# A change to a kernel

A Trainium2 kernel in raw Bass. Each change is traced through the code before it is run; then its result is given, and at the end why.

## The inputs

From the reference program:

~~~python
D_MODEL = 1024
BATCH = 1
SEQ = 256
DEPTH = 1
CHUNK = 64
Q_BLOCK = 128
A_HEADS = 8
A_HEAD_DIM = 64
A_WIDTH = A_HEADS * A_HEAD_DIM
IDX_HEADS = 8
IDX_DIM = 64
IDX_TOPK_MAX = 256
B_HEADS = 4
B_QK_DIM = 64
B_V_DIM = 128
B_QK_WIDTH = B_HEADS * B_QK_DIM
B_WIDTH = B_HEADS * B_V_DIM
MIX_WIDTH = A_WIDTH + B_WIDTH
IN_WIDTH = 3 * A_WIDTH + IDX_HEADS * IDX_DIM + IDX_DIM + IDX_HEADS + 2 * B_QK_WIDTH + 2 * B_WIDTH
REL_BUCKETS = 32
REL_MAX_DIST = 128
N_EXPERTS = 32
TOP_K = 4
D_FF = 1024
SWIGLU_LIMIT = 7.0
SWIGLU_ALPHA = 1.702
ROPE_BASE = 10000.0
RMS_EPS = 1e-5
LN_EPS = 1e-6
kernel_name = "hybrid_dsa_retention_moe_block"
_drawn_inputs = setup_inputs
def setup_inputs(seed: int = 0) -> dict:
    key = jax.random.key(seed)
    ks = jax.random.split(key, 16)
    f32 = jnp.float32
    def nrm(k, shape, scale):
        return jax.random.normal(k, shape, f32) * scale
    return {
        "x": nrm(ks[0], (BATCH, SEQ, D_MODEL), 1.0),
        "norm1_gain": 1.0 + nrm(ks[1], (DEPTH, D_MODEL), 0.02),
        "w_in": nrm(ks[2], (DEPTH, D_MODEL, IN_WIDTH), D_MODEL ** -0.5),
        "rel_bias": nrm(ks[3], (REL_BUCKETS, A_HEADS), 0.5),
        "idx_k_ln_gain": 1.0 + nrm(ks[4], (DEPTH, IDX_DIM), 0.02),
        "idx_k_ln_bias": nrm(ks[5], (DEPTH, IDX_DIM), 0.02),
        "ret_gn_gain": 1.0 + nrm(ks[6], (DEPTH, B_WIDTH), 0.02),
        "w_out": nrm(ks[7], (DEPTH, MIX_WIDTH, D_MODEL), MIX_WIDTH ** -0.5),
        "norm2_gain": 1.0 + nrm(ks[8], (DEPTH, D_MODEL), 0.02),
        "w_router": nrm(ks[9], (DEPTH, D_MODEL, N_EXPERTS), D_MODEL ** -0.5),
        "b_router": nrm(ks[10], (DEPTH, N_EXPERTS), 0.01),
        "w_mlp1": nrm(ks[11], (DEPTH, N_EXPERTS, D_MODEL, 2 * D_FF), D_MODEL ** -0.5),
        "b_mlp1": nrm(ks[12], (DEPTH, N_EXPERTS, 2 * D_FF), 0.01),
        "w_mlp2": nrm(ks[13], (DEPTH, N_EXPERTS, D_FF, D_MODEL), D_FF ** -0.5),
        "b_mlp2": nrm(ks[14], (DEPTH, N_EXPERTS, D_MODEL), 0.01),
        "final_gain": 1.0 + nrm(ks[15], (D_MODEL,), 0.02),
    }
def setup_inputs(seed=0):
    import zlib
    import numpy as np
    out = dict(_drawn_inputs(seed))
    spreads = {}
    factors = {'b_mlp1': 8.0, 'b_mlp2': 8.0, 'final_gain': 2.863}
    for name, (base, spread) in spreads.items():
        noise = np.random.default_rng([zlib.crc32(name.encode()), seed]).standard_normal(out[name].shape)
        drawn = base * np.exp(spread * noise) if base else spread * noise
        out[name] = jnp.asarray(drawn.astype(out[name].dtype))
    for name, factor in factors.items():
        out[name] = (out[name] * factor).astype(out[name].dtype)
    return out
~~~

## The kernel

This version passes the check below. Parts that the changes do not touch are left out, as marked.

~~~python
import numpy as np
import concourse.bass as bass
from concourse import mybir
from contextlib import ExitStack
F32 = mybir.dt.float32
BF16 = mybir.dt.bfloat16
I32 = mybir.dt.int32
ALU = mybir.AluOpType
ACT = mybir.ActivationFunctionType
AX = mybir.AxisListType
P = 128
D = 1024
S = 256
TT = S // P
# ... lines 15 to 19 left out
NE, TOPK, FF = 32, 4, 1024
SLOTS = 64
HALVES = 14
# ... lines 23 to 47 left out
    before = (np.arange(P)[:, None] < np.arange(P)[None, :]).astype(np.float32)
# ... lines 49 to 55 left out
def hybrid_block(nc, x, norm1_gain, w_in, rel_bias, idx_k_ln_gain, idx_k_ln_bias, ret_gn_gain, w_out,
# ... lines 57 to 59 left out
    with ctx:
# ... lines 61 to 64 left out
        w1r = sb("w1r", [P, 16, 2048])
# ... lines 66 to 79 left out
        st = sb("st", [P, 112])
# ... lines 81 to 83 left out
        def carve(region, at, shape):
            n = int(np.prod(shape))
            v = region[:, at:at + n]
# ... lines 87 to 92 left out
        low = w1r[:, 8:12, :].rearrange("p a b -> p (a b)")
        high = w1r[:, 12:16, :].rearrange("p a b -> p (a b)")
        win = [w1r[:, 2 * i:2 * i + 2, :].rearrange("p a (k n) -> p (a k) n", k=4) for i in range(4)]
# ... lines 96 to 134 left out
        before, ones = carve(arena, 3400, [P]), carve(arena, 3528, [P])
# ... lines 136 to 142 left out
        ysb = carve(arena, 3840, [2, 512])
        gT = carve(arena, 4864, [2, S])
        actT = carve(arena, 5376, [4, P])
        gT_last = carve(arena, 768, [2, S])
# ... lines 147 to 149 left out
        fgb = w1r[:, 8, 0:1024]
        res = w1r[:, 9:10, :].rearrange("p a (t d) -> p (a t) d", t=TT)
        ps = ctx.enter_context(nc.psum_tensor("ps", [P, 8, 512], F32))
# ... lines 153 to 184 left out
        w1_in = [sem(f"w1_in{i}") for i in range(8)]
        w2_in = [sem(f"w2_in{i}") for i in range(2)]
        w1_half = [sem(f"w1_half{i}") for i in range(4)]
        w1_early = sem("w1_early")
        w2_last = [sem(f"w2_last{i}") for i in range(6)]
        w1_used = sem("w1_used"); w2_used = sem("w2_used")
# ... lines 191 to 194 left out
        act_tr = sem("act_tr"); actT_sb = sem("actT_sb"); y_sb = sem("y_sb")
        gT_tr = sem("gT_tr"); gT_sb = sem("gT_sb"); scattered = sem("scattered"); added = [sem(f"added{t}") for t in range(TT)]
        shifted = sem("shifted")
        y_dve = sem("y_dve"); part_sum = sem("part_sum"); based = sem("based"); fin_sq = sem("fin_sq"); fin_inv = sem("fin_inv"); fin_root = sem("fin_root"); res_ready = sem("res_ready")
        last_dma = sem("last_dma")
# ... lines 200 to 202 left out
        w1_v = w_mlp1[0].rearrange("e (c p i a) f -> e c i p (a f)", c=2, p=P, i=2)
# ... lines 204 to 208 left out
        def _(sp):
# ... lines 210 to 213 left out
            def load_w1(e, i, pair):
                sp.dma_start(w1r[:, 2 * pair:2 * pair + 2, :].rearrange("p a f -> p (a f)"), w1_v[e, i // 2, i % 2]).then_inc(w1_in[pair], 16)
# ... lines 216 to 231 left out
            sp.dma_start(w1r[:, 6, :], w1_v[0, 1, 1, :, 0:2048]).then_inc(w1_in[3], 16)
            sp.dma_start(w1r[:, 7, :], w1_v[2, 1, 1, :, 2048:4096]).then_inc(w1_in[3], 16)
# ... lines 234 to 260 left out
            sp.dma_start(w1_extra, w1_v[0, 1, 1, :, 2048:4096]).then_inc(w1_in[3], 16)
            def next_half(base, e, par, h):
                sp.wait_ge(w1_used, 8 * base + (8 * (e - 2) + 4 * h + 4))
                at = 8 * par + 4 * h
                sp.dma_start(w1r[:, at:at + 4, :].rearrange("p a f -> p (a f)"), w1_c[e, h]).then_inc(w1_half[2 * par + h], 16)
            def next_w1(base, e, par, pairs=range(4)):
                for i in pairs:
                    sp.wait_ge(w1_used, 8 * base + (8 * (e - 2) + 2 * i + 2))
                    load_w1(e, i, 4 * par + i)
# ... lines 270 to 273 left out
            def last_w2(base):
                for e, at in ((NE - 2, 0), (NE - 1, 4)):
                    sp.wait_ge(w1_used, 8 * base + 8 * (NE - 2) + at + 2)
                    sp.dma_start(w1r[:, at:at + 2, :].rearrange("p a f -> p (a f)"), w2_v[e, 0]).then_inc(w2_last[at // 2], 16)
                    sp.wait_ge(w1_used, 8 * base + 8 * (NE - 2) + at + 4)
                    if at == 0:
                        sp.dma_start(w1r[:, 2:4, :].rearrange("p a f -> p (a f)"), w2_v[e, 1]).then_inc(w2_last[1], 16)
                    else:
                        sp.dma_start(w1r[:, 6, :], w2_v[e, 1, :, 0:2048]).then_inc(w2_last[3], 16)
                        sp.dma_start(w1r[:, 7, 0:1024], w2_v[e, 1, :, 2048:3072]).then_inc(w2_last[4], 16)
                        sp.dma_start(w1r[:, 7, 1024:2048], w2_v[e, 1, :, 3072:4096]).then_inc(w2_last[5], 16)
            def rest_of_sweep(base):
                def ahead(e, x, par):
                    next_w2(base, e)
                    next_half(base, x, par, 0)
                    next_half(base, x, par, 1)
                def between(e, x, par):
# ... lines 291 to 306 stand in the diff
                next_w2(base, 4)
                with sp.Fori(3, 6) as m:
                    between(2 * m - 1, 2 * m + 1, 1)
                    between(2 * m, 2 * m + 2, 0)
                with sp.Fori(6, NE // 2 - 1) as m:
                    ahead(2 * m - 1, 2 * m + 1, 1)
                    ahead(2 * m, 2 * m + 2, 0)
                next_w1(base, NE - 1, 1)
                next_w2(base, NE - 3)
# ... lines 316 to 318 left out
            n = sp.value_load(n_sweeps[0:1, 0:1], min_val=1, max_val=SWEEPS)
            with sp.If(n > 1):
                with sp.Fori(1, n) as r:
                    base = sp.snap(r * NE)
                    sp.wait_ge(w2_used, 4 * base)
                    next_w1(base, 0, 0)
                    next_w2(base, 0)
                    next_w1(base, 1, 1)
                    rest_of_sweep(base)
# ... lines 328 to 339 stand in the diff
            def link(ins):
                chain[0] += 1
                ins.then_inc(pool_chain, 1)
                pool.wait_ge(pool_chain, chain[0])
            for half in (slice(0, 64), slice(64, 128)):
                pool.dma_start(ln_rows[0:1, half], idx_k_ln_gain).then_inc(ln_in, 16)
                pool.dma_start(ln_rows[1:2, half], idx_k_ln_bias).then_inc(ln_in, 16)
            pool.dma_start(onehot[0:32, :], c_onehot).then_inc(rel_in, 16)
            pool.dma_start(relb[0:32, :], rel_bias).then_inc(rel_in, 16)
# ... lines 349 to 355 left out
            for dst, which in ((xcos, 0), (xsin, 1)):
                for tt in range(TT):
                    tab = rot[:, which, tt:tt + 1, :].to_broadcast((P, 16, 32))
                    link(nc.gpsimd.tensor_tensor(dst[:, tt, :].rearrange("p (g n) -> p g n", n=32), raw[:, tt], tab, ALU.mult))
# ... lines 360 to 376 left out
        def _(act):
# ... lines 378 to 496 left out
            def sigmoid(base, e):
                act.wait_ge(glu_ready, base + e + 1)
                if not (isinstance(e, int) and e == 0 and isinstance(base, int)):
# ... lines 500 to 504 left out
            def take_y(base, e, par):
                act.wait_ge(w2_used, 4 * base + 4 * (e + 1))
                lo = 64 * par
                nc.scalar.activation(ysb[lo:lo + 64, 0, :], ps[lo:lo + 64, 4, :], ACT.Copy)
                hi = 64 - lo
                nc.scalar.activation(ysb[hi:hi + 64, 1, :], ps[hi:hi + 64, 5, :], ACT.Copy).then_inc(y_sb, 1)
            def take_y_half(base, e, par, bank=4):
                act.wait_ge(w2_used, 4 * base + 4 * (e + 1))
                lo = 64 * par
                nc.scalar.activation(ysb[lo:lo + 64, 0, :], ps[lo:lo + 64, bank, :], ACT.Copy).then_inc(y_sb, 1)
# ... lines 515 to 517 left out
            def take_gT(half_base, m, to=gT):
                act.wait_ge(gT_tr, half_base + m + 1)
                nc.scalar.activation(to, ps[:, 6, :].rearrange("p (a n) -> p a n", a=2), ACT.Copy).then_inc(gT_sb, 1)
            def step(base, hb, m, par, first=False, last=False):
                e = 2 * m + par
                if not (first and par == 0):
                    sigmoid(base, e - 1)
                take_hg(base, e + 1)
                if not (first and par == 0):
# ... lines 527 to 529 left out
                if not (first and par == 0) and not last:
                    take_y(base, e - 1, 1 - par)
            def final(base, hb):
                sigmoid(base, NE - 2)
                take_act(base, NE - 2, actT_30)
                take_gT(hb, NE // 2 - 1, gT_last)
# ... lines 536 to 541 left out
            def sweep(base, hb, start=False):
                if not start:
                    take_hg(base, 0)
                step(base, hb, 0, 0, first=True)
                if start:
                    take_gateT()
                step(base, hb, 0, 1, first=True)
                with act.Fori(1, NE // 2 - 1) as m:
                    step(base, hb, m, 0)
                    step(base, hb, m, 1)
                step(base, hb, NE // 2 - 1, 0, last=True)
                final(base, hb)
            sweep(0, 0, start=True)
            act.wait_ge(sweeps_ready, 1)
            n = act.value_load(n_sweeps[0:1, 0:1], min_val=1, max_val=SWEEPS)
            with act.If(n > 1):
                with act.Fori(1, n) as r:
                    sweep(act.snap(r * NE), act.snap(r * (NE // 2)))
            def root(t):
                act.wait_ge(fin_sq, t + 1)
                nc.scalar.activation(st[:, 4 + t:5 + t], st[:, t:t + 1], ACT.Sqrt, scale=1.0 / D, bias=spare[:, 2:3]).then_inc(fin_root, 1)
            act.wait_ge(part_sum, 3 * n)
            nc.scalar.activation(arena[:, 2304:3328], ps[:, 0:2, :].rearrange("p b n -> p (b n)"), ACT.Square,
# ... lines 565 to 575 stand in the diff
            v = nc.vector
            chain = [0]
            def link(ins):
                chain[0] += 1
                ins.then_inc(dve_chain, 1)
                dve.wait_ge(dve_chain, chain[0])
            v.memset(spare[:, 1:2], 1.0).then_inc(one_ready, 1)
            v.memset(zeros, 0.0).then_inc(zeros_ready, 1)
            v.memset(spare[:, 2:3], RMS_EPS).then_inc(eps_ready, 1)
# ... lines 585 to 588 left out
            for g in range(4):
                t, k = g // 2, 4 * (g % 2)
                dve.wait_ge(xt_done, g + 1)
                v.tensor_tensor(hT[:, k:k + 4, P * t:P * t + P], ps[:, 4 + g, :].rearrange("p (k n) -> p k n", k=4),
                                cols[:, k:k + 4].rearrange("p (k a) -> p k a", a=1).to_broadcast((P, 4, P)),
                                ALU.mult).then_inc(hT_ready, 1)
# ... lines 595 to 597 left out
            link(v.tensor_scalar(st[:, 96:98], st[:, 6:8], -1.0, None, ALU.mult))
            link(v.tensor_scalar(st[:, 98:100], st[:, 6:8], DH ** -0.5, None, ALU.mult))
            for t in range(TT):
                ins = v.tensor_scalar(diag[:, t, :], ident, st[:, 6 + t:7 + t], None, ALU.mult)
# ... lines 602 to 611 left out
            for t in range(TT):
                v.tensor_scalar(kin[:, t, :].rearrange("p (a n) -> p a n", a=2),
                                kiw[:, t, 0:64].rearrange("p (a n) -> p a n", a=1).to_broadcast((P, 2, 64)),
                                mv[:, t, 0:1], st[:, 30 + t:31 + t], ALU.subtract, ALU.mult).then_inc(kin_ready, 1)
            for t in range(TT):
                link(v.tensor_scalar(kiw[:, t, 64:72], kiw[:, t, 64:72], st[:, 6 + t:7 + t], IDX_SCALE, ALU.mult, ALU.mult))
# ... lines 618 to 622 left out
            v.tensor_scalar(kiT, ps[:, 4, 0:S], cols[:, LNG:LNG + 1], cols[:, LNB:LNB + 1], ALU.mult, ALU.add).then_inc(kiT_sb, 1)
            for h in range(AH):
                dve.wait_ge(idx_relu, h // 2 + 1)
                hot = relu[:, (h // 2) % 2, h % 2, :]
                for t, (a, b) in enumerate(((0, P), (P, KW))):
                    w = kiw[:, t, 64 + h:65 + h]
                    if h == 0:
                        ins = v.tensor_scalar(score[:, a:b], hot[:, a:b], w, None, ALU.mult)
                    else:
                        ins = v.scalar_tensor_tensor(score[:, a:b], hot[:, a:b], w, score[:, a:b], ALU.mult, ALU.add)
# ... lines 633 to 648 left out
            v.tensor_scalar(left[:, 0:P], left[:, 0:P], -3.2e38, MASKED, ALU.is_gt, ALU.mult).then_inc(mask_ready, 1)
            v.tensor_scalar(left[:, P:KW], left[:, P:KW], -3.2e38, MASKED, ALU.is_gt, ALU.mult).then_inc(mask_ready, 1)
# ... lines 651 to 656 left out
            for e in range(2):
                ins = v.tensor_scalar(sel_z[:, e, :], pick[0:96, e:e + 1].to_broadcast((96, SLOTS)), 1.0, None, ALU.mult)
            ins.then_inc(late_consts, 1)
            for t in range(TT):
# ... lines 661 to 663 left out
                v.scalar_tensor_tensor(gb[:, t, :], ps[:, t, :], st[:, 6 + t:7 + t], gb[:, t, :], ALU.mult, ALU.mult).then_inc(g_silu, 1)
            dve.wait_ge(dec_in, 16)
            for h in range(BH):
                dve.wait_ge(ret_s, h // 2 + 1)
                v.tensor_tensor(sT[:, h, :], ps[:, 4 + h, 0:KW], dec[:, h, :], ALU.mult).then_inc(sT_sb, 1)
# ... lines 669 to 680 left out
            for t in range(TT):
                for h in range(BH):
                    j = 4 * t + h
                    ins = v.tensor_scalar(yb[:, t, BV * h:BV * h + BV], ps[:, 4 + t, BV * h:BV * h + BV], gm[:, j, 0:1],
                                          st[:, 80 + j:81 + j], ALU.subtract, ALU.mult)
                link(ins)
                v.tensor_tensor(yb[:, t, :], yb[:, t, :], gb[:, t, :], ALU.mult).then_inc(yb_ready, 1)
            dve.wait_ge(proj_done, 7)
            dve.wait_ge(row_sb, 1)
            for b in range(2):
                v.tensor_tensor(kaT[:, 2 * b:2 * b + 2, :], ps[:, b, :].rearrange("p (g n) -> p g n", g=2),
                                rstd_row.rearrange("p (a n) -> p a n", a=1).to_broadcast((P, 2, S)), ALU.mult).then_inc(ka_sb, 1)
            for b in range(2):
                dve.wait_ge(ob_tr, b + 1)
                v.tensor_tensor(mixT[:, 4 + 2 * b:6 + 2 * b, :], ps[:, 6 + b, :].rearrange("p (k n) -> p k n", k=2),
                                cols[:, GN + 2 * b:GN + 2 * b + 2].rearrange("p (k a) -> p k a", a=1).to_broadcast((P, 2, S)),
                                ALU.mult).then_inc(mixB_sb, 1)
            for h in range(AH):
                dve.wait_ge(log_mm, h // 2 + 1)
                dve.wait_ge(L_ready, h // 2 + 1)
                v.scalar_tensor_tensor(L[:, h, 0:P], ps[:, 4 + h % 4, 0:P], st[:, 98:99], L[:, h, 0:P], ALU.mult, ALU.add)
                v.scalar_tensor_tensor(L[:, h, P:KW], ps[:, 4 + h % 4, P:KW], st[:, 99:100], L[:, h, P:KW], ALU.mult, ALU.add).then_inc(log_sb, 1)
# ... lines 703 to 705 left out
                v.tensor_scalar(st[:, 16 + 2 * h:18 + 2 * h], st[:, 16 + 2 * h:18 + 2 * h], -1.0, None, ALU.mult).then_inc(nmax_ready, 1)
            for h in range(AH):
                dve.wait_ge(exp_done, h + 1)
                link(v.reciprocal(st[:, 48 + 2 * h:50 + 2 * h], st[:, 32 + 2 * h:34 + 2 * h]))
                v.tensor_scalar(L[:, h, 0:P], L[:, h, 0:P], st[:, 48 + 2 * h:49 + 2 * h], None, ALU.mult)
                v.tensor_scalar(L[:, h, P:KW], L[:, h, P:KW], st[:, 49 + 2 * h:50 + 2 * h], None, ALU.mult).then_inc(p_norm, 1)
# ... lines 712 to 726 left out
            def half2(t):
                dve.wait_ge(squared, 3 + 2 * t)
                v.tensor_scalar(st[:, 104 + t:105 + t], st[:, 100 + 2 * t:101 + 2 * t], 1.0 / D, RMS_EPS, ALU.mult, ALU.add).then_inc(first_half, 1)
# ... lines 730 to 735 left out
            def choose(t):
                dve.wait_ge(route_mm, t + 1)
                dve.wait_ge(norm2_ready, t + 1)
                link(v.scalar_tensor_tensor(lg[:, t, 0:NE], ps[:, 6 - 3 * t, 0:NE], st[:, 6 + t:7 + t], br[:, :], ALU.mult, ALU.add))
# ... lines 740 to 743 left out
                v.tensor_scalar(st[:, 8 + t:9 + t], top8[:, t, 0:1], -1.0, None, ALU.mult).then_inc(top_ready, 1)
            def place(t, mm_done, count):
                dve.wait_ge(mm_done, count)
                link(v.scalar_tensor_tensor(rank[:, t, :], ps[:, 6, 64 + NE * t:64 + NE * t + NE], FAR, chosen[:, t, :], ALU.add, ALU.mult))
                v.tensor_scalar(onehotP[:, 0, t, :], slotn, rank[:, t, 0:1], st[:, 6 + t:7 + t],
                                ALU.is_equal, ALU.mult).then_inc(first_pick, 1)
            dve.wait_ge(wr_in, 16)
            v.tensor_tensor(wr, wr, cols[:, G2:G2 + KD].rearrange("p (k a) -> p k a", a=1).to_broadcast((P, KD, NE)),
                            ALU.mult).then_inc(wr_ready, 1)
# ... lines 753 to 770 left out
            def gates():
                for t in range(TT):
                    dve.wait_ge(ex_done, t + 1)
                    link(v.reciprocal(st[:, 20 + t:21 + t], st[:, 10 + t:11 + t]))
                    v.scalar_tensor_tensor(gate[:, t, :], ex[:, t, :], st[:, 20 + t:21 + t], chosen[:, t, :], ALU.mult, ALU.mult).then_inc(gates_ready, 1)
# ... lines 776 to 783 left out
            def one_hot(base, e, par, free=True):
                if free:
                    dve.wait_ge(hg_tr, base + e - 1)
                    dve.wait_ge(w1_used, 8 * base + 8 * (e - 1))
                if not (isinstance(e, int) and e == 1 and isinstance(base, int)):
                    v.tensor_scalar(sel_z[:, par, :], pick[0:96, bass.ds(e, 1)].to_broadcast((96, SLOTS)), 1.0, None, ALU.mult)
                for t in range(TT):
                    ins = v.tensor_scalar(onehotP[:, par, t, :], slotn, rank[:, t, bass.ds(e, 1)], st[:, 6 + t:7 + t],
                                          ALU.is_equal, ALU.mult)
                ins.then_inc(p_ready, 1)
            def take_hgT(base, e, par):
                dve.wait_ge(hg_tr, base + e + 1)
                v.tensor_tensor(hgT[:, par].rearrange("p j (c n) -> p (j c) n", c=2), ps[:, 7, :].rearrange("p (b n) -> p b n", b=8),
                                cols[:, GQ:GQ + 8].rearrange("p (b a) -> p b a", a=1).to_broadcast((P, 8, SLOTS)),
                                ALU.mult).then_inc(hgT_sb, 1)
            def take_first_hgT():
                for i in range(2):
                    dve.wait_ge((first_made, hg_tr)[i], 2 - i)
                    ins = v.tensor_tensor(hgT[:, 0, 2 * i:2 * i + 2].rearrange("p j (c n) -> p (j c) n", c=2),
                                          ps[:, 7 - i, 256 * i:256 * i + 256].rearrange("p (b n) -> p b n", b=4),
                                          cols[:, GQ + 4 * i:GQ + 4 * i + 4].rearrange("p (b a) -> p b a", a=1).to_broadcast((P, 4, SLOTS)),
                                          ALU.mult)
                    ins.then_inc((hgT_part, hgT_sb)[i], 1)
            def gated_one_hot(base, hb, e, m, par, free=True):
                if par == 0 and free:
                    dve.wait_ge(gT_tr, hb + m)
                for t in range(TT):
                    for which in range(2):
                        at = 64 * (par ^ which)
                        ins = v.tensor_scalar(gated[:, t, which, at:at + 64], slotn, rank[:, t, bass.ds(e, 1)],
                                              gate[:, t, bass.ds(e, 1)], ALU.is_equal, ALU.mult)
                ins.then_inc(gated_ready, 1)
            def swiglu(base, e, zb, free=True, lin=lin):
                z = ps[:, zb:zb + 2, :].rearrange("p b n -> p (b n)").rearrange("p (q j a) -> p q j a", j=4, a=2)
                dve.wait_ge(w1_used, 8 * base + 8 * (e + 1))
                g3, l3 = (w.rearrange("p (j q) -> p q j", j=4) for w in (glu, lin))
                if free:
# ... lines 821 to 824 left out
                v.scalar_tensor_tensor(lin, lin, 1.0, glu, ALU.add, ALU.mult).then_inc(prod_ready, 1)
                dve.wait_ge(prod_ready, base + e + 1)
                dve.wait_ge(sig_ready, base + e + 1)
                v.tensor_tensor(lin, lin, sig, ALU.mult).then_inc(act_ready, 1)
            def add_back(hb, j, t):
                for c in range(2):
                    sl = acc[:, t, 512 * c:512 * c + 512]
                    if c == 0:
                        dve.wait_ge(scattered, 2 * hb + 2 * j + t + 1)
                    ins = v.tensor_tensor(sl, ps[:, 4 + c, :], sl, ALU.add)
                ins.then_inc(added[t], 1)
            def step(base, hb, m, par, first=False):
                e = 2 * m + par
                one_hot(base, e + 1, 1 - par, free=not (first and par == 0))
                if not (first and par == 0):
                    swiglu(base, e - 1, 2 * (1 - par), free=not (first and par == 1))
                if par == 1 and not first:
                    add_back(hb, m - 1, 0)
                take_hgT(base, e + 1, 1 - par)
                if par == 1 and not first:
                    add_back(hb, m - 1, 1)
                if par == 1:
                    gated_one_hot(base, hb, e + 1, m + 1, 0)
                else:
                    gated_one_hot(base, hb, e + 1, m, 1)
            def take_y_half(base, e, par, bank=4):
                dve.wait_ge(w2_used, 4 * base + 4 * (e + 1))
                hi = 64 - 64 * par
                v.tensor_copy(ysb[hi:hi + 64, 1, :], ps[hi:hi + 64, bank + 1, :]).then_inc(y_dve, 1)
            def base_sum(rb, t):
                dve.wait_ge(part_sum, 3 * rb + t + 1)
                v.tensor_copy(ps[:, 2 * t:2 * t + 2, :].rearrange("p b n -> p (b n)"), acc[:, t, :]).then_inc(based, 1)
            def final(base, rb):
                swiglu(base, NE - 2, 0)
                base_sum(rb, 0)
                swiglu(base, NE - 1, 2, free=False, lin=lin_last)
                take_y_half(base, NE - 3, 1)
                base_sum(rb, 1)
                take_y_half(base, NE - 2, 0)
                take_y_half(base, NE - 1, 1, bank=6)
            def restore(r):
                dve.wait_ge(scattered, r * NE)
                for t in range(TT):
                    v.tensor_copy(acc[:, t, :], ps[:, 2 * t:2 * t + 2, :].rearrange("p b n -> p (b n)")).then_inc(added[t], 2)
            def sweep(base, hb, rb, start=False):
                if start:
                    gates()
                    dve.wait_ge(late_consts, 1)
                else:
                    one_hot(base, 0, 0, free=False)
# ... lines 875 to 878 left out
                step(base, hb, 0, 0, first=True)
                if start:
                    count_sweeps()
                gated_one_hot(base, hb, 0, 0, 0, free=False)
                step(base, hb, 0, 1, first=True)
# ... lines 884 to 887 left out
                final(base, rb)
            sweep(0, 0, 0, start=True)
            dve.wait_ge(sweeps_ready, 1)
            n = dve.value_load(n_sweeps[0:1, 0:1], min_val=1, max_val=SWEEPS)
            with dve.If(n > 1):
                with dve.Fori(1, n) as r:
                    v.tensor_scalar(rank[:, :, :], rank[:, :, :], -float(SLOTS), None, ALU.add).then_inc(shifted, 1)
                    dve.wait_ge(shifted, r)
                    restore(r)
                    sweep(dve.snap(r * NE), dve.snap(r * (NE // 2)), r)
# ... lines 898 to 915 stand in the diff
            pe.wait_ge(zeros_ready, 1)
            for i in range(5):
                mm(ps[:, 0, 0:S], zeros[:, 0:P], zeros, start=True, stop=True)
            pe.wait_ge(small_in, 16)
            for t in range(TT):
                pe.wait_ge(x_in[t], 16)
                for g in range(2):
                    for k in range(4):
# ... lines 924 to 928 left out
            def one_tile(w, bank, n, t):
                for k in range(KD):
                    ins = mm(ps[:, bank + t, 0:n], hT[:, k, P * t:P * t + P], w[:, k, 0:n], start=(k == 0), stop=(k == KD - 1))
# ... lines 932 to 936 left out
            def by_head(w, bank):
                for g in range(4):
                    for k in range(KD):
                        ins = mm(ps[:, bank + g // 2, S * (g % 2):S * (g % 2) + S], w[:, k, P * g:P * g + P], hT[:, k, :],
# ... lines 941 to 953 left out
            mm(ps[0:AH, 5, 0:REL], relb[0:32, :], onehot[0:32, :], start=True, stop=True)
# ... lines 955 to 961 left out
            halves = (slice(0, 64), slice(64, 128))
            def index_scores(j):
# ... lines 964 to 971 left out
                for i, rows in enumerate(halves):
                    mm(ps[:, b + i, 0:P], qiT[rows, j, 0:P], kiT[rows, 0:P], start=True, stop=True)
                for i, rows in enumerate(halves):
                    ins = mm(ps[:, b + i, P:KW], qiT[rows, j, P:S], kiT[rows, :], start=True, stop=True)
# ... lines 976 to 978 left out
            for t in range(TT):
                for k in range(KD):
                    ins = mm(ps[:, t, :], hT[:, k, P * t:P * t + P], win[C_QKB][:, k, :], start=(k == 0), stop=(k == KD - 1))
# ... lines 982 to 987 left out
            for which in range(2):
                for g in range(2):
                    for t in range(TT):
                        at = 256 * which + 128 * g
                        ins = nc.tensor.transpose(ps[:, 4 + which, S * g + P * t:S * g + P * t + P], qkb[:, t, at:at + 128], ident)
                ins.then_inc(qkbT_tr, 1)
            pe.wait_ge(diag_ready, 1)
            mm(ps[:, 6, 0:S], ones_early, diag.rearrange("p t n -> p (t n)"), start=True, stop=True).then_inc(row_mm, 1)
# ... lines 996 to 999 left out
            for g in range(2):
                for i, rows in enumerate(halves):
                    mm(ps[:, 4 + 2 * g + i, 0:S], kbT[rows, g, 0:P], qbT[rows, g, :], start=True, stop=True)
                for i, rows in enumerate(halves):
                    ins = mm(ps[:, 4 + 2 * g + i, S:KW], kbT[rows, g, P:S], qbT[rows, g, P:S], start=True, stop=True)
# ... lines 1005 to 1008 left out
            for h in range(BH):
                ins = mm(ps[:, 4, BV * h:BV * h + BV], sT[:, h, 0:P], vb[:, 0, BV * h:BV * h + BV], start=True, stop=True)
            ins.then_inc(ret_y, 1)
            for h in range(BH):
                mm(ps[:, 5, BV * h:BV * h + BV], sT[:, h, P:S], vb[:, 0, BV * h:BV * h + BV], start=True, stop=False)
                ins = mm(ps[:, 5, BV * h:BV * h + BV], sT[:, h, S:KW], vb[:, 1, BV * h:BV * h + BV], start=False, stop=True)
# ... lines 1015 to 1023 left out
            def logits(j):
# ... lines 1025 to 1031 left out
                for i, rows in enumerate(halves):
                    mm(ps[:, b + i, 0:P], qaT[rows, j, 0:P], kaT[rows, j, 0:P], start=True, stop=True)
                for i, rows in enumerate(halves):
                    ins = mm(ps[:, b + i, P:KW], qaT[rows, j, P:S], kaT[rows, j, :], start=True, stop=True)
# ... lines 1036 to 1039 left out
            for t in range(TT):
                for k in range(KD):
                    ins = mm(ps[:, 2 + t, :], hT[:, k, P * t:P * t + P], win[C_VA % 4][:, k, :], start=(k == 0), stop=(k == KD - 1))
# ... lines 1043 to 1046 left out
            for t in range(TT):
                if t == 1:
                    pe.wait_ge(va_sb, 2)
                for c in range(2):
                    for k in range(4, 8):
                        ins = mm(ps[:, 2 * t + c, :], mixT[:, k, P * t:P * t + P], wout[:, k, 512 * c:512 * c + 512], start=(k == 4), stop=False)
            ins.then_inc(half_mm, 1)
            def values(g):
# ... lines 1055 to 1058 left out
                for i, rows in enumerate(halves):
                    h = 2 * g + i
                    mm(ps[rows, 6 + g % 2, 0:S], va[:, 0, DH * h:DH * h + DH], pT[:, h % 4, 0:S], start=True, stop=False)
                for i, rows in enumerate(halves):
                    h = 2 * g + i
                    ins = mm(ps[rows, 6 + g % 2, P:S], va[:, 1, DH * h:DH * h + DH], pT[:, h % 4, S:KW], start=False, stop=True)
# ... lines 1065 to 1078 left out
            def project(t, c, ks=range(4)):
                for k in ks:
                    ins = mm(ps[:, 2 * t + c, :], mixT[:, k, P * t:P * t + P], wout[:, k, 512 * c:512 * c + 512], start=False, stop=(k == 3))
# ... lines 1082 to 1090 left out
            def route(t):
                for k in range(KD):
# ... lines 1093 to 1096 left out
                    ins = mm(ps[:, 6 - 3 * t, 0:NE], x2T[:, k, P * t:P * t + P], wr[:, k, :], start=(k == 0), stop=(k == KD - 1))
                ins.then_inc(route_mm, 1)
            def gather_first(t):
# ... lines 1100 to 1102 left out
                for c in range(2):
                    ins = mm(ps[64 * c:64 * c + 64, 4, :], onehotP[:, 0, t, :],
# ... lines 1105 to 1107 left out
            def z_bias(base, e, par, free=True):
                if free:
                    pe.wait_ge(z_read, base + e - 1)
                for n in range(2):
                    for c in range(2):
                        at = 1024 * c + 512 * n
                        mm(ps[64 * c:64 * c + 64, 2 * par + n, :], sel_z[:, par, :], bias3[:, at:at + 512], start=True, stop=False)
# ... lines 1115 to 1126 left out
            mm(ps[:, 6, 64:64 + NE], before, chosen[:, 0, :], start=True, stop=True).then_inc(rank_mm, 1)
            x2_T(1, 1)
            route(1)
            mm(ps[:, 6, 64 + NE:64 + 2 * NE], ones, chosen[:, 0, :], start=True, stop=False)
            gather_first(0)
            pe.wait_ge(chosen_ready, 2)
            mm(ps[:, 6, 64 + NE:64 + 2 * NE], before, chosen[:, 1, :], start=False, stop=True).then_inc(rank_mm, 1)
            pe.wait_ge(bias_part, 3)
            pe.wait_ge(late_consts, 2)
            z_bias(0, 0, 0, free=False)
            gather_first(1).then_inc(first_made, 1)
            mm(ps[:, 5, 0:NE], ones, chosen[:, 0, :], start=True, stop=False)
            mm(ps[:, 5, 0:NE], ones, chosen[:, 1, :], start=False, stop=True).then_inc(count_mm, 1)
# ... lines 1140 to 1144 left out
            def gather(base, e, par):
                pe.wait_ge(p_ready, base + e)
                for t in range(TT):
                    for c in range(2):
                        ins = mm(ps[64 * c:64 * c + 64, 6, :], onehotP[:, par, t, :],
                                 h2[:, t, :].rearrange("p (j c q) -> p c j q", j=4, c=2)[:, c],
                                 start=(t == 0), stop=(t == TT - 1))
                ins.then_inc(gathered, 1)
            def gather_T(base, e):
                pe.wait_ge(hg_sb, base + e)
                for j in range(4):
                    ins = nc.tensor.transpose(ps[:, 7, P * j:P * j + P], hg[:, P * j:P * j + P], ident)
                ins.then_inc(hg_tr, 1)
            def z_rows(base, lap, k, par, halves, early=None, row=None):
                if halves and k % 4 == 0:
                    pe.wait_ge(w1_half[2 * par + k // 4], 16 * lap)
                if not halves and k % 2 == 0:
                    pe.wait_ge(w1_in[4 * par + k // 2], 16 * lap + (32 if par == 0 and k == 6 else 0))
                if early is not None:
                    pe.wait_ge(w1_early, 16 * early)
                for n in range(2):
                    for c in range(2):
                        at = 1024 * c + 512 * n
                        ins = mm(ps[64 * c:64 * c + 64, 2 * par + n, :], hgT[:, par, k % 4, 64 * (k // 4):64 * (k // 4) + 64],
                                 (w1r[:, 8 * par + k, :] if row is None else row)[:, at:at + 512], start=False, stop=(k == 7))
                ins.then_inc(w1_used, 1)
# ... lines 1171 to 1176 left out
            def hgT_until(e):
                return min(e + 3, NE) if isinstance(e, int) else e + 3
            def down(base, wb, e, par, free=True, ks=range(8)):
                pe.wait_ge(actT_sb, base + e + 1)
                if free:
                    pe.wait_ge(y_sb, base + e)
                for k in ks:
                    if k % 4 == 0:
                        pe.wait_ge(w2_in[k // 4], 16 * wb + 16 * (e + 1))
                    for c in range(2):
                        at = 64 * (par ^ c)
                        col = 1024 * (k % 2) + 512 * c
                        ins = mm(ps[at:at + 64, 4 + c, :], actT[:, k % 4, 64 * (k // 4):64 * (k // 4) + 64],
# ... lines 1190 to 1192 left out
            def down_late(par, row, act, ks, landed, hb, bank=4):
                for k in ks:
                    if k in landed:
                        pe.wait_ge(w2_last[landed[k]], hb + 16)
                    for c in range(2):
                        at = 64 * (par ^ c)
                        col = 1024 * (k % 2) + 512 * c
                        ins = mm(ps[at:at + 64, bank + c, :], act[:, k % 4, 64 * (k // 4):64 * (k // 4) + 64],
                                 w1r[:, row + k // 2, col:col + 512], start=(k == 0), stop=(k == 7))
                    if k % 2 == 1:
                        ins.then_inc(w2_used, 1)
            def gate_T():
                pe.wait_ge(gates_ready, TT)
                for i in range(4):
                    ins = mm(ps[32 * i:32 * i + 32, 4, 0:P], gate[:, i // 2, :], ident, start=True, stop=True)
                ins.then_inc(first_made, 1)
            def scatter(base, hb, j, t):
                if t == 0:
                    pe.wait_ge(y_sb, base + 2 * j + 2)
# ... lines 1212 to 1214 left out
                with_bias = isinstance(base, int) and isinstance(j, int) and j == 0
                if with_bias:
                    pe.wait_ge(b2_in, 64)
                    pe.wait_ge(first_copied, 3)
                    for c in range(2):
                        at = 64 * t + 32 * c
                        mm(ps[:, 4 + c, :], gateT[at:at + 32, :], b2f[at:at + 32, :], start=True, stop=False)
                for c in range(2):
                    ins = mm(ps[:, 4 + c, :], gT[:, c, P * t:P * t + P], ysb[:, c, :], start=not with_bias, stop=True)
                ins.then_inc(scattered, 1)
            def open_sum(t):
# ... lines 1226 to 1234 stand in the diff
                pe.wait_ge(hg_sb, base + (NE - 1 if isinstance(j, int) and j == NE // 2 - 1 else 2 * j + 2))
                for which in range(2):
                    for t in range(TT):
                        ins = nc.tensor.transpose(ps[:, 6, S * which + P * t:S * which + P * t + P], gated[:, t, which, :], ident)
                ins.then_inc(gT_tr, 1)
            def step(base, hb, wb, rb, m, par, first=False, last=False):
                e = 2 * m + par
                halves = not (isinstance(m, int) and m < 2)
                if halves:
                    lap = rb * (HALVES - par) + m - 1
                else:
                    lap = rb * (2 + par) + m + 1
                head = first and par == 0
# ... lines 1248 to 1257 stand in the diff
                if not head:
                    gather(base, e + 1, 1 - par)
                if head and isinstance(base, int):
                    pe.wait_ge(hgT_sb, base + e + 1)
                z_rows(base, lap, 2, par, halves)
# ... lines 1263 to 1275 stand in the diff
                if not head:
                    act_T(base, e - 1)
# ... lines 1278 to 1284 stand in the diff
                    if first and isinstance(base, int):
                        pe.wait_ge(first_copied, 3)
                    down(base, wb, e - 1, 1 - par, free=not (first and par == 1))
            def final(base, hb, wb, rb):
                e, lap = NE - 1, rb * 3 + 3
                pe.wait_ge(hgT_sb, base + e + 1)
                z_bias(base, e, 1)
                for k in range(4):
                    z_rows(base, lap, k, 1, False)
                pe.wait_ge(z_read, base + e)
                open_sum(0)
                for k in range(4, 6):
                    z_rows(base, lap, k, 1, False)
                act_T(base, e - 1)
# ... lines 1299 to 1324 stand in the diff
                    pe.wait_ge(added[1], hb)
                    gather(base, 0, 0)
                    gather_T(base, 0)
                step(base, hb, wb, rb, 0, 0, first=True)
                if start:
                    gate_T()
                step(base, hb, wb, rb, 0, 1, first=True)
                step(base, hb, wb, rb, 1, 0)
                step(base, hb, wb, rb, 1, 1)
                with pe.Fori(2, NE // 2 - 1) as m:
                    step(base, hb, wb, rb, m, 0)
                    step(base, hb, wb, rb, m, 1)
                step(base, hb, wb, rb, NE // 2 - 1, 0, last=True)
                final(base, hb, wb, rb)
# ... lines 1339 to 1360 left out
~~~

## The check

Each version is built for the chip and then run in the instruction-level simulator with its race detector on. The run must end, and the outputs must be finite and agree with the reference within bounds. A version can fail by a data race, a semaphore race, a deadlock, NaN or inf, wrong values, a read of memory that it has not written, or a refusal by the build. The simulator fills memory that was never written with NaN and refuses most reads of bytes that still belong to an earlier tile.

## Change 1, to the kernel above

~~~diff
--- before.py
+++ after.py
@@ -291,16 +291,19 @@
                     next_half(base, x, par, 0)
                     next_w2(base, e)
                     next_half(base, x, par, 1)
-                for k in range(4):
-                    sp.wait_ge(w1_used, 8 * base + k + 1)
-                    sp.dma_start(w1r[:, k, :], w1_v[2, 0, k // 2, :, 2048 * (k % 2):2048 * (k % 2) + 2048]).then_inc((w1_early, w1_in[k // 2])[k % 2], 16)
+                def by_row(e, par, rows):
+                    for k in rows:
+                        pair = 4 * par + k // 2
+                        sp.wait_ge(w1_used, 8 * base + 8 * (e - 2) + k + 1)
+                        sp.dma_start(w1r[:, 8 * par + k, :], w1_v[e, k // 4, k // 2 % 2, :, 2048 * (k % 2):2048 * (k % 2) + 2048]).then_inc((w1_early, w1_in[pair])[k % 2], 16)
+                by_row(2, 0, range(6))
                 if isinstance(base, int):
-                    next_w1(base, 2, 0, range(2, 3))
                     sp.wait_ge(w1_used, 7)
                     sp.dma_start(w1r[:, 6, :], w1_v[2, 1, 1, :, 0:2048]).then_inc(w1_in[3], 16)
                 else:
-                    next_w1(base, 2, 0, range(2, 4))
-                next_w1(base, 3, 1)
+                    next_w1(base, 2, 0, range(3, 4))
+                by_row(3, 1, range(2))
+                next_w1(base, 3, 1, range(1, 4))
                 ahead(1, 4, 0)
                 ahead(2, 5, 1)
                 ahead(3, 6, 0)
@@ -328,12 +331,13 @@
             sp.wait_ge(w1_used, n * (8 * NE))
             sp.dma_start(fgb, final_gain.rearrange("(a d) -> a d", a=1).to_broadcast((P, D))).then_inc(last_dma, 16)
             out_v = out[0].rearrange("(t p) d -> p t d", p=P)
-            for i, (t, c) in enumerate(((0, 0), (0, 1), (1, 0))):
-                sp.wait_ge(res_ready, i + 1)
-                sp.dma_start(out_v[:, t, 512 * c:512 * c + 512], res[:, t, 512 * c:512 * c + 512]).then_inc(last_dma, 16)
+            sp.wait_ge(res_ready, 1)
+            sp.dma_start(out_v[:, 0], res[:, 0, :]).then_inc(last_dma, 16)
+            sp.wait_ge(res_ready, 2)
+            sp.dma_start(out_v[:, 1, 0:512], res[:, 1, 0:512]).then_inc(last_dma, 16)
             sp.wait_ge(fin_root, 3)
             sp.dma_start(out_v[:, 1, 512:1024], res[:, 1, 512:1024]).then_inc(last_dma, 16)
-            sp.wait_ge(last_dma, 80)
+            sp.wait_ge(last_dma, 64)
         @block.gpsimd
         def _(pool):
             chain = [0]
@@ -565,11 +569,10 @@
                                  accum_out=st[:, 0:1]).then_inc(fin_sq, 1)
             root(0)
             act.wait_ge(scattered, n * NE)
-            act.wait_ge(fin_inv, 1)
             nc.scalar.activation(arena[:, 2304:3328], ps[:, 2:4, :].rearrange("p b n -> p (b n)"), ACT.Square,
                                  accum_out=st[:, 1:2]).then_inc(fin_sq, 1)
             root(1)
-            act.wait_ge(fin_inv, 3)
+            act.wait_ge(fin_inv, 4)
             nc.scalar.activation(res[:, 1, 512:1024], res[:, 1, 512:1024], ACT.Copy, scale=st[:, 7:8]).then_inc(fin_root, 1)
         @block.vector
         def _(dve):
@@ -898,18 +901,16 @@
             def inverse(t):
                 dve.wait_ge(fin_root, t + 1)
                 v.reciprocal(st[:, 6 + t:7 + t], st[:, 4 + t:5 + t]).then_inc(fin_inv, 1)
-                dve.wait_ge(fin_inv, t + 2)
-            def result(t, c):
-                v.scalar_tensor_tensor(res[:, t, 512 * c:512 * c + 512], ps[:, 2 * t + c, :], st[:, 6 + t:7 + t],
-                                       fgb[:, 512 * c:512 * c + 512], ALU.mult, ALU.mult).then_inc(res_ready, 1)
+                dve.wait_ge(fin_inv, t + 3)
             dve.wait_ge(last_dma, 16)
+            dve.wait_ge(part_sum, 3 * n)
+            v.tensor_tensor(res[:, 0, :], ps[:, 0:2, :].rearrange("p b n -> p (b n)"), fgb, ALU.mult).then_inc(fin_inv, 1)
             dve.wait_ge(scattered, n * NE)
             v.tensor_tensor(res[:, 1, 512:1024], ps[:, 3, :], fgb[:, 512:1024], ALU.mult).then_inc(fin_inv, 1)
             inverse(0)
-            result(0, 0)
-            result(0, 1)
+            v.tensor_scalar(res[:, 0, :], res[:, 0, :], st[:, 6:7], None, ALU.mult).then_inc(res_ready, 1)
             inverse(1)
-            result(1, 0)
+            v.scalar_tensor_tensor(res[:, 1, 0:512], ps[:, 2, :], st[:, 7:8], fgb[:, 0:512], ALU.mult, ALU.mult).then_inc(res_ready, 1)
         @block.tensor
         def _(pe):
             mm = nc.tensor.matmul
@@ -1226,9 +1227,13 @@
                 for c in range(2):
                     ins = mm(ps[:, 2 * t + c, :], bias3[:, 0:P], bias3[:, 0:512], start=True, stop=False)
                 ins.then_inc(part_sum, 1)
-            def add_pair(t, gates, stop=False):
+            def add_pair(t, gates):
                 for c in range(2):
-                    ins = mm(ps[:, 2 * t + c, :], gates[:, c, P * t:P * t + P], ysb[:, c, :], start=False, stop=stop)
+                    mm(ps[:, 2 * t + c, :], gates[:, c, P * t:P * t + P], ysb[:, c, :], start=False, stop=False)
+            def add_expert(t, par, gates, stop=False):
+                for c in range(2):
+                    at = 64 * (par ^ c)
+                    ins = mm(ps[:, 2 * t + c, :], gates[at:at + 64, c, P * t:P * t + P], ysb[at:at + 64, c, :], start=False, stop=stop)
                 return ins
             def gates_T(base, hb, j):
                 pe.wait_ge(gated_ready, base + 2 * j + 2)
@@ -1248,10 +1253,9 @@
                 if head and isinstance(base, int):
                     pe.wait_ge(hgT_part, 1)
                 else:
+                    z_bias(base, e, par, free=not first)
                     pe.wait_ge(hgT_sb, base + e + 1)
-                if not (first and par == 0 and isinstance(base, int)):
-                    z_bias(base, e, par, free=not first)
-                z_rows(base, lap, 0, par, halves, early=2 * rb + 2 if isinstance(m, int) and (m, par) == (1, 0) else None)
+                z_rows(base, lap, 0, par, halves, early=4 * rb + 4 if isinstance(m, int) and (m, par) == (1, 0) else None)
                 z_rows(base, lap, 1, par, halves)
                 if par == 0 and not first:
                     pe.wait_ge(gT_sb, hb + m)
@@ -1263,13 +1267,9 @@
                 if par == 1 and not first:
                     scatter(base, hb, m - 1, 0)
                 z_rows(base, lap, 3, par, halves)
-                if head:
-                    gather(base, e + 1, 1 - par)
-                else:
+                if not head:
                     gather_T(base, e + 1)
                 z_rows(base, lap, 4, par, halves)
-                if head:
-                    gather_T(base, e + 1)
                 if par == 1 and not first:
                     scatter(base, hb, m - 1, 1)
                 z_rows(base, lap, 5, par, halves)
@@ -1278,7 +1278,11 @@
                 z_rows(base, lap, 6, par, halves)
                 if par == 1:
                     gates_T(base, hb, m)
+                if head:
+                    gather(base, e + 1, 1 - par)
                 z_rows(base, lap, 7, par, halves, row=w1_extra if head and isinstance(base, int) else None)
+                if head:
+                    gather_T(base, e + 1)
                 if not head and not last:
                     if par == 1 and not first:
                         pe.wait_ge(added[1], hb + m)
@@ -1299,26 +1303,32 @@
                 gates_T(base, hb, NE // 2 - 1)
                 for k in range(6, 8):
                     z_rows(base, lap, k, 1, False)
+                pe.wait_ge(based, 2 * rb + 1)
+                pe.wait_ge(y_sb, base + e - 2)
+                add_expert(0, 0, gT)
                 down(base, wb, e - 2, 1, ks=range(4))
                 pe.wait_ge(z_read, base + e + 1)
                 open_sum(1)
                 down(base, wb, e - 2, 1, ks=range(4, 8))
                 pe.wait_ge(actT_sb, base + e)
                 act_T(base, e, lin_last)
-                pe.wait_ge(based, 2 * rb + 1)
                 pe.wait_ge(y_sb, base + e - 1)
                 pe.wait_ge(y_dve, 3 * rb + 1)
-                add_pair(0, gT)
+                add_expert(0, 1, gT)
                 pe.wait_ge(based, 2 * rb + 2)
                 add_pair(1, gT)
                 down_late(0, 0, actT_30, range(8), {0: 0, 4: 1}, hb)
                 pe.wait_ge(actT_sb, base + e + 1)
                 down_late(1, 4, actT_last, range(8), {0: 2, 4: 3, 6: 4, 7: 5}, hb, bank=6)
                 pe.wait_ge(gT_sb, hb + NE // 2)
+                pe.wait_ge(y_sb, base + e)
+                pe.wait_ge(y_dve, 3 * rb + 2)
+                for t in range(TT):
+                    add_expert(t, 0, gT_last)
                 pe.wait_ge(y_sb, base + e + 1)
                 pe.wait_ge(y_dve, 3 * rb + 3)
-                add_pair(0, gT_last, stop=True).then_inc(part_sum, 1)
-                add_pair(1, gT_last, stop=True).then_inc(scattered, 4)
+                add_expert(0, 1, gT_last, stop=True).then_inc(part_sum, 1)
+                add_expert(1, 1, gT_last, stop=True).then_inc(scattered, 4)
             def sweep(base, hb, wb, rb, start=False):
                 if not start:
                     pe.wait_ge(added[0], hb)
~~~

### Trace

1. Hunks in the diff's order.
   - SP `by_row`: `w1r` rows 0..5 for expert 2, rows 8 and 9 for expert 3; `w1_early`, `w1_in[0..2]`, `w1_in[4]`.
   - SP tail: three output DMAs instead of four; `res_ready`, `last_dma`.
   - ACT tail: `fin_inv` wait of 1 removed, wait of 3 becomes 4; PSUM banks 0..3.
   - DVE tail: `res[:, 0, :]` formed from banks 0:2 behind `part_sum`; `fin_inv` renumbered.
   - PE `add_expert`: 64-row contractions into banks 0..3.
   - PE `step`: `z_bias` ahead of the `hgT_sb` wait; `early` is `4 * rb + 4`; the head's `gather` and `gather_T` move to k=6 and k=7.
   - PE `final`: adds per expert; `y_sb`, `y_dve`, `based`, `part_sum`, `scattered`.

2. SP rows. For e=2, k=0..5 the waits are `w1_used` >= 1..6, each the increment of the `z_rows` that read that row. The source index `[e, k // 4, k // 2 % 2]` with offset `2048 * (k % 2)` matches `load_w1`. Even rows 0, 2, 4 give `w1_early` 48; odd rows bring `w1_in[0..2]` to 32. Then row 6 waits for 7. For e=3, rows 0 and 1 wait for 9 and 10, fill `w1r` 8 and 9, and bring `w1_early` to 64 and `w1_in[4]` to 32. Pairs 1..3 follow at 12, 14, 16.

3. Can PE's wait be met too early, or never? At (m,par)=(1,0), `early=4` asks for 64, the sum of all four DMAs, so no partial mixture meets it. The latest slot wait among them is `w1_used` >= 10, and PE has reached 16. Lap is 2, so `w1_in[0..2]` >= 32 is met. `w1_in[3]` asks 32+32=64: three initial DMAs plus row 6 give 64. With rb=1, `w1_early` totals 128 = 16*8, and `next_w1(base, 2, 0, range(3, 4))` supplies `w1_in[3]` 96 = 16*4+32. Expert 3's row 0 is covered by the same wait, earlier on PE's queue. Closed.

4. `z_bias` before `hgT_sb`. Is `sel_z` written? `one_hot(e)` writes it before `p_ready`, and `gather(e)` waited on that in the preceding step; in the start sweep expert 1's copy comes from `late_consts`, which PE waited for. Are the banks free? For ordinary e, `z_read` >= base+e-1 is kept. For expert 1 in the start sweep, PE has passed `p_ready` 1 in `gather(1)` and `hg_sb` 1 in `gather_T(1)`, behind earlier DVE and ACT instructions. For a repeated sweep the waits `added[0], hb` and `added[1], hb` cover `restore`: 14 add-backs plus 2 is 16 per sweep. Closed.

5. Head moves. `gather(1)` writes bank 6, whose upper half `take_first_hgT` reads; PE waits `hgT_sb` >= 1 before row 2, so the later gather is safe. `one_hot(1)` has `free=False` and so does not depend on rows 6 or 7. `gather_T(1)` still follows `gather(1)`, and DVE takes hgT only after it. No cycle.

6. `add_expert` operands. `gated` places an expert at `64 * (par ^ which)`, and `ysb` holds it at the same rows for half c, so `at = 64 * (par ^ c)` selects matching halves. Start partitions 0 and 64 are legal row tiles. Could two row tiles write one bank together? The final sequence is b0/row0, b1/row64, b2/row0, b3/row64, then b0/row64, b1/row0, b2/row64, b3/row0. Adjacent entries use different banks, and a bank's two writes are four matmuls apart. The tensor page states that matmuls start and finish in order.

7. `final`, e=31. `add_expert(0, 0, gT)` uses expert 28: `y_sb` >= base+29, written whole by ACT's `take_y`. `gT` for pair 14 was waited for in step m=15. `based` >= 2*rb+1 needs only `open_sum(0)` and DVE past `swiglu(30)`, which `act_T(30)` already required. No deadlock. Expert 29 uses `y_dve` 3*rb+1; expert 30 uses `y_sb` base+31 and `y_dve` 3*rb+2; expert 31 uses +32 and +3. Expert 31 writes `ysb` rows disjoint from expert 30's reads. `part_sum` stays 3 per sweep and `scattered` is 28+4=32. The stop flags fall on the last adds. Closed.

8. Output tail counts. `last_dma` is 16 + 3*16 = 64. `res_ready` 1 guards `res[:, 0]`, 2 guards `res[:, 1, 0:512]`, `fin_root` 3 guards the rest. `fin_inv`: product 0 gives 1, product 1 gives 2, reciprocals 3 and 4; `inverse` waits 3 and 4. ACT's wait for 4 covers both `st[:, 7:8]` and the scaled half. Writing row 9 of `w1r` is behind `last_dma` 16, hence behind SP's `w1_used` wait. Values agree.

9. PSUM readers in the tail. What orders ACT and DVE on banks 0 and 1? ACT does `act.wait_ge(part_sum, 3 * n)` then reads `ps[:, 0:2, :]` for Square. DVE now does `dve.wait_ge(part_sum, 3 * n)` then `v.tensor_tensor(res[:, 0, :], ps[:, 0:2, :]...`. Both leave on the same increment; the only other DVE condition is `last_dma` 16, for a DMA released once all z rows were used, so probably already met. Each streams 1024 elements from bank 0 into bank 1 over all partitions. Before the change DVE read banks 0 and 1 only after `inverse(0)`, hence after ACT's `fin_root` 1.

10. Banks 2 and 3. ACT waits `scattered, n * NE` and squares `ps[:, 2:4, :]`; DVE waits the same and reads `ps[:, 3, :]`. The deleted `act.wait_ge(fin_inv, 1)` put DVE's bank 3 read first. That wait carried no data ACT used, as Square writes `arena` and `st[:, 1:2]`; bank separation is what it supplied. Bank 2's later DVE read still follows `inverse(1)` and `fin_root` 2.

11. Is a read beside a read a fault? The Trainium skill's PSUM page says two different engines among TensorE, ScalarE and VectorE on one bank and quadrant at once collide, reads against reads included, with wrong data returned. By plain byte-overlap rules two reads would not race, so the outcome depends on bank conflicts being checked.

12. Weighing. SP rows, PE counts, the split adds and the output semaphores all close. The open item is the unordered ACT and DVE reads of banks 0 and 1, met first, then of bank 3. The forecast is a PSUM bank conflict, with reserve for a detector that ignores pairs of reads.

Verdict before the run: it fails with a data race (chance of passing: 38 in 100).

### Result

The version failed with a data race.

~~~text
PsumBankConflict: PSUM bank conflict (core 0): PE WRITE(ps) and the earlier PE WRITE(ps) both use PSUM bank 0, partitions 0-31, and nothing orders them: the earlier instruction is PE instruction #2567 and engine PE is only synchronized with PE instructions through #2566. PSUM collision: two Tensor Engine matmuls from different row tiles (stationary operands at SBUF partitions 0 and 64, tiling mode 64x128) write the same PSUM bank quadrant (partitions 0-127 and 0-127) without ordering. The PE array runs different row tiles of one tiling mode concurrently; on trn2 this is NRT error 1004 (PSUM_COLLISION) at 4 or more fp32 columns per matmul and silently wrong sums at 1-2 columns.
Prior Instruction I-3384 :  PE Matmult wait:S[y_dve]>=2 out=[dt.float32@ps_set:[[4096, 128], [1, 512]]] in=[dt.float32@arena_set+3840:[[5888, 64], [1, 512]], dt.float32@arena_set+768:[[5888, 64], [1, 128]]] start_tensor_calc=False stop_tensor_calc=False tile_size=(64, 128) tile_position=(0, 0) 
Current Instruction I-3390 :  PE Matmult wait:S[y_dve]>=3 out=[dt.float32@ps_set:[[4096, 128], [1, 512]]] in=[dt.float32@arena_set+380672:[[5888, 64], [1, 512]], dt.float32@arena_set+377600:[[5888, 64], [1, 128]]] start_tensor_calc=False stop_tensor_calc=True tile_size=(64, 128) tile_position=(64, 0) 
~~~

## Trying a fix

I-3384 is the bank 0 matmul of `add_expert(0, 0, gT_last)`, row tile 0. I-3390 is that of `add_expert(0, 1, gT_last, stop=True)`, row tile 64. Its wait `y_dve` >= 3 needs only `down_late`, issued before I-3384, so nothing PE waited for follows #2567. The change's split of a 128-row add brought this; queue order does not separate row tiles. Banks 1, 2 and 3 repeat it. The `gT` adds are separated: `y_sb` >= base+e-1 follows a later `down`. A completion increment on the last expert 30 add, waited for by PE, orders all banks and keeps the split; `part_sum` can carry it, becoming four per sweep. Steps 9 and 10 found a like gap between ACT and DVE: `fin_sq` must precede the first product, and `fin_inv` 2 the second Square.

~~~diff
--- before.py
+++ after.py
@@ -565,9 +565,10 @@
                 act.wait_ge(fin_sq, t + 1)
                 nc.scalar.activation(st[:, 4 + t:5 + t], st[:, t:t + 1], ACT.Sqrt, scale=1.0 / D, bias=spare[:, 2:3]).then_inc(fin_root, 1)
-            act.wait_ge(part_sum, 3 * n)
+            act.wait_ge(part_sum, 4 * n)
             nc.scalar.activation(arena[:, 2304:3328], ps[:, 0:2, :].rearrange("p b n -> p (b n)"), ACT.Square,
                                  accum_out=st[:, 0:1]).then_inc(fin_sq, 1)
             root(0)
             act.wait_ge(scattered, n * NE)
+            act.wait_ge(fin_inv, 2)
             nc.scalar.activation(arena[:, 2304:3328], ps[:, 2:4, :].rearrange("p b n -> p (b n)"), ACT.Square,
                                  accum_out=st[:, 1:2]).then_inc(fin_sq, 1)
@@ -856,5 +857,5 @@
                 v.tensor_copy(ysb[hi:hi + 64, 1, :], ps[hi:hi + 64, bank + 1, :]).then_inc(y_dve, 1)
             def base_sum(rb, t):
-                dve.wait_ge(part_sum, 3 * rb + t + 1)
+                dve.wait_ge(part_sum, 4 * rb + t + 1)
                 v.tensor_copy(ps[:, 2 * t:2 * t + 2, :].rearrange("p b n -> p (b n)"), acc[:, t, :]).then_inc(based, 1)
             def final(base, rb):
@@ -904,5 +905,5 @@
                 dve.wait_ge(fin_inv, t + 3)
             dve.wait_ge(last_dma, 16)
-            dve.wait_ge(part_sum, 3 * n)
+            dve.wait_ge(fin_sq, 1)
             v.tensor_tensor(res[:, 0, :], ps[:, 0:2, :].rearrange("p b n -> p (b n)"), fgb, ALU.mult).then_inc(fin_inv, 1)
             dve.wait_ge(scattered, n * NE)
@@ -1325,5 +1326,7 @@
                 pe.wait_ge(y_dve, 3 * rb + 2)
                 for t in range(TT):
-                    add_expert(t, 0, gT_last)
+                    ins = add_expert(t, 0, gT_last)
+                ins.then_inc(part_sum, 1)
+                pe.wait_ge(part_sum, 4 * rb + 3)
                 pe.wait_ge(y_sb, base + e + 1)
                 pe.wait_ge(y_dve, 3 * rb + 3)
~~~

Matmuls complete in order, so `part_sum` at `4 * rb + 3` covers the expert 30 adds before any expert 31 add. Each sweep gives two opens, this one and the stop: four, hence `4 * rb + t + 1` and `4 * n`. The tail runs Square 0, product 0, product 1, Square 1, with no cycle, and `fin_sq` 1 implies the replaced wait. Risks: a `part_sum` use in a left-out line, and a fault in tail code not yet reached. Chance of passing: 86 in 100.

The patched version passed the check.

The run confirms that the 64-row adds and the recounted `part_sum` pass; the patched version was not run on a chip. It cures the fault and keeps the split adds. It gives up the overlap of the expert 30 adds with the expert 31 adds, and of ACT with DVE at their banks. No run tested the `fin_sq` and `fin_inv` hunks alone. "`fin_sq` must precede the first product" is false: either order would separate the readers, and the same holds for product 1 and the second Square.

## Why change 1 failed

Different row tiles of one tiling mode must not write one PSUM bank quadrant together, and software must synchronise them; the rule is in the message and on the Trainium skill's PSUM page. Before the change each of these adds was an `add_pair` over all 128 rows, so no second row tile existed. The same page gives error 1004 on a chip at 4 or more fp32 columns, and these matmuls write 512.

The trace in hindsight. The trace reached the outcome by a wrong cause: steps 9 to 12 rested it on ACT and DVE reads, while PE's own adds fail first. Step 6 is false where it answers the row-tile question with "matmuls start and finish in order": the bank order it lists is right, but different row tiles of one tiling mode run concurrently and, where they write one bank quadrant, need a wait or an explicit drain between them. Step 12 is false twice: "the split adds" do not close, and the ACT and DVE reads are not the only open item, nor the first fault met. Step 3 has a harmless slip: the latest slot wait among the four `w1_early` DMAs is `w1_used` >= 9, for row 8; the wait for 10 belongs to row 9, which increments `w1_in[4]`. The ACT and DVE overlap on banks 0, 1 and 3 is a likely second fault that no run reached unordered. The patched version orders it, so the results do not settle whether the checker flags two reads.

To carry over. When a full-height accumulation is split into 64-row matmuls, check, for each PSUM bank quadrant that both row tiles write, that the later write is ordered after the earlier one's completion: PE waits for a semaphore incremented by the earlier matmul or by a matmul after it, directly or through another engine that waited for it, or an explicit drain of PE stands between them. The surviving `add_expert(0, 0, gT)` and `add_expert(0, 1, gT)` have this because expert 29's `down` is issued between them and `y_dve` at `3 * rb + 1` depends on its `w2_used`.
